# A change to a kernel

A Trainium2 kernel in Tile. Each change is traced through the code before it is run; then its result is given, and at the end why.

## The inputs

From the reference program:

~~~python
D_MODEL = 1024
BATCH = 1
SEQ = 1024
DEPTH = 1
HEAD_DIM = 64
HEADS_PER_GROUP = 4
DILATED_GROUPS = ((128, 1), (512, 4), (2048, 16))
N_GROUPS = len(DILATED_GROUPS)
N_ATTN_HEADS = N_GROUPS * HEADS_PER_GROUP
ATTN_WIDTH = N_ATTN_HEADS * HEAD_DIM
ATTN_OUT_WIDTH = HEADS_PER_GROUP * HEAD_DIM
ROT_DIM = HEAD_DIM // 4
ROPE_THETA = 500000.0
BLOCK = 128
POOL_WINDOWS = (2, 4, 8, 16)
POOL_GROUP_WIDTH = 128
POOL_WIDTH = len(POOL_WINDOWS) * POOL_GROUP_WIDTH
N_BRANCHES = 2
IN_WIDTH = 3 * ATTN_WIDTH + POOL_WIDTH + N_BRANCHES * D_MODEL
D_FF = 2816
RMS_EPS = 1e-6
kernel_name = "hybrid_dilated_attn_pool_macaron_block"
_drawn_inputs = setup_inputs
def setup_inputs(seed: int = 0) -> dict:
    key = jax.random.key(seed)
    ks = jax.random.split(key, 20)
    f32 = jnp.float32
    def nrm(k, shape, fan_in):
        return jax.random.normal(k, shape, f32) * (fan_in ** -0.5)
    def gain(k, shape):
        return 1.0 + 0.02 * jax.random.normal(k, shape, f32)
    L = DEPTH
    return {
        "x": jax.random.normal(ks[0], (BATCH, SEQ, D_MODEL), f32),
        "ffn1_norm": gain(ks[1], (L, D_MODEL)),
        "ffn1_w1": nrm(ks[2], (L, D_MODEL, D_FF), D_MODEL),
        "ffn1_w3": nrm(ks[3], (L, D_MODEL, D_FF), D_MODEL),
        "ffn1_w2": nrm(ks[4], (L, D_FF, D_MODEL), D_FF),
        "mix_norm": gain(ks[5], (L, D_MODEL)),
        "w_in": nrm(ks[6], (L, D_MODEL, IN_WIDTH), D_MODEL),
        "w_branch_attn": nrm(ks[7], (L, ATTN_OUT_WIDTH, D_MODEL), ATTN_OUT_WIDTH),
        "w_branch_pool": nrm(ks[8], (L, POOL_WIDTH, D_MODEL), POOL_WIDTH),
        "pool_w": nrm(ks[9], (L, len(POOL_WINDOWS), POOL_GROUP_WIDTH, POOL_GROUP_WIDTH), POOL_GROUP_WIDTH),
        "pool_scale": gain(ks[10], (L, POOL_WIDTH)),
        "w_out": nrm(ks[11], (L, D_MODEL, D_MODEL), D_MODEL),
        "ffn2_norm": gain(ks[12], (L, D_MODEL)),
        "ffn2_w1": nrm(ks[13], (L, D_MODEL, D_FF), D_MODEL),
        "ffn2_w3": nrm(ks[14], (L, D_MODEL, D_FF), D_MODEL),
        "ffn2_w2": nrm(ks[15], (L, D_FF, D_MODEL), D_FF),
        "final_norm": gain(ks[16], (D_MODEL,)),
    }
def setup_inputs(seed=0):
    import zlib
    import numpy as np
    out = dict(_drawn_inputs(seed))
    spreads = {}
    factors = {'ffn1_norm': 6.117,
     'mix_norm': 5.766,
     'pool_scale': 17.093,
     'ffn2_norm': 24.269,
     'final_norm': 8.19}
    for name, (base, spread) in spreads.items():
        noise = np.random.default_rng([zlib.crc32(name.encode()), seed]).standard_normal(out[name].shape)
        drawn = base * np.exp(spread * noise) if base else spread * noise
        out[name] = __import__('jax').numpy.asarray(drawn.astype(out[name].dtype))
    for name, factor in factors.items():
        out[name] = (out[name] * factor).astype(out[name].dtype)
    return out
~~~

## The kernel

This version passes the check below. Parts that the changes do not touch are left out, as marked.

~~~python
import math
from contextlib import ExitStack
import numpy as np
import concourse.bass as bass
import concourse.tile as tile
from concourse import mybir
from concourse._compat import with_exitstack
F32 = mybir.dt.float32
F32R = mybir.dt.float32r
AF = mybir.ActivationFunctionType
OP = mybir.AluOpType
AX = mybir.AxisListType
P = 128
S = 1024
D = 1024
NT = S // P
KT = D // P
DFF = 2816
NFT = DFF // P
EPS = 1e-6
HALF = 512
# ... lines 22 to 36 left out
class Stream:
    def __init__(self, nc, pool):
        self.nc, self.pool = nc, pool
        self.pieces, self.tiles = [], {}
        self.depth = self.n_loaded = self.n_used = self.n_back = self.end = 0
    def load(self):
        while self.n_loaded < min(self.end, self.n_back + self.depth):
# ... lines 44 to 58 left out
    def get(self):
        j = self.n_used
        self.n_used += 1
        return self.tiles.pop(j)
# ... lines 63 to 65 left out
NPAIR = NFT // 2
PAIRS = [slice(j, min(j + 2, NPAIR)) for j in range(0, NPAIR, 2)]
class Product:
    def __init__(self, left, right, loads, drops, to):
        self.left, self.right, self.loads, self.drops, self.to = left, right, loads, drops, to
# ... lines 71 to 79 left out
MIX = []
# ... lines 81 to 85 left out
AHEAD = 4
# ... lines 87 to 119 left out
):
    nc = tc.nc
    ve, ac, gp, pe = nc.vector, nc.scalar, nc.gpsimd, nc.tensor
# ... lines 123 to 125 left out
    keep = ctx.enter_context(sbuf("keep", "right"))
# ... lines 127 to 131 left out
    def tmp(name):
        return keep.tile([P, 1024], F32, tag="tmp", bufs=TMP_BUFS, name=name)
    def row(name):
        return keep.tile([P, 1024], F32, tag="raw", bufs=RAW_BUFS, name=name)
    def h_tile(name):
        return keep.tile([P, D], F32, tag="h", bufs=NT, name=name)
# ... lines 138 to 150 left out
    raws = Stream(nc, keep)
    def ffn_pieces(w1, w3, w2, ahead):
        order = [(j, w, i) for j in range(NPAIR) for w in (w1, w3) for i in range(2)]
        order.sort(key=lambda o: (o[2], o[0]) if o[0] < ahead else (2,))
        spare = lambda j, i: (h_tile,) if ahead == 3 and (j, i) == (0, 1) else ()
        raws.pieces += [(w[2 * j + i], (1024,), *spare(j, i)) for j, w, i in order]
        by = w2.rearrange("(j o p) c -> o p j c", o=2, p=P)
        for m in DOWN:
            for js in PAIRS:
                for k, n in m.loads:
                    raws.pieces.append((by[k][:, js, n * HALF:(n + 1) * HALF], (js.stop - js.start, HALF)))
# ... lines 162 to 178 left out
    for m, pr in enumerate(DOWN):
        for s in range(2):
            if m > 0 and len(pr.right) > 1:
                late_o[m, s] = len(LATE)
                LATE.append(([w_o_block(kn, s) for kn in pr.right[:2]], pr.right[2], 1024))
    late_w = [dram.tile([P, 2, late[2]], F32, name=f"late_w{i}") for i, late in enumerate(LATE)]
    ffn_pieces(w1a, w3a, w2a, 3)
    blocks_of = [mix_blocks(*m) for m in MIX]
    raws.pieces += [b[0] for b in blocks_of[:AHEAD]]
    for q, b in enumerate(blocks_of):
        raws.pieces += b[1:] if q < AHEAD else b
        if 0 < q <= len(LATE):
            raws.pieces += LATE[q - 1][0]
    raws.end = len(raws.pieces)
    ffn_pieces(w1b, w3b, w2b, 2)
    inv = {}
    def squares(t, out):
        inv[t] = small.tile([P, 2], F32, tag="nst", name=f"nst_{t}")
        ac.activation(out, h[t], AF.Square, accum_out=inv[t][:, 0:1])
    def inverse(t):
        st = inv[t]
        ve.tensor_scalar(st[:, 0:1], st[:, 0:1], 1.0 / D, EPS, op0=OP.mult, op1=OP.add)
        gp.tensor_tensor(st[:, 1:2], st[:, 0:1], mhalf, op=OP.pow)
    def scaled(t, out, gain):
        ve.scalar_tensor_tensor(out, h[t], inv.pop(t)[:, 1:2], gain, op0=OP.mult, op1=OP.mult)
    def scaled_part(t, c, gain):
        ve.scalar_tensor_tensor(h[t][:, c], h[t][:, c], inv[t][:, 1:2], gain[:, c], op0=OP.mult, op1=OP.mult)
    def norm_rows(t, gain, name, alloc=row):
        y = alloc(f"hn_{name}{t}")
        squares(t, y)
        inverse(t)
# ... lines 210 to 212 left out
    LOWS, HIGHS = slice(0, HALF), slice(HALF, S)
    def sums_of_x(pool, name, order, **kw):
        return {
            s: tuple(pool.tile([P, 4, HALF], F32R, name=f"x{part}_{s}_{name}", **kw) for part in ("hi", "lo"))
            for s in order
        }
    class Sevens:
        def __init__(self, name, X, fw, fs=None):
            self.name, self.X, self.fw, self.fs = name, X, fw, fs or fw
            self.n_lo = 0
        def half_tile(self, tag, n):
            return self.fs.tile([P, HALF], F32, tag=tag, bufs=4, name=f"{tag}_{self.name}{n}")
# ... lines 225 to 231 left out
        def product(self, p, w, x, start=True):
            hi, lo = self.X[x]
            for k in range(4):
                r = slice(k * P, (k + 1) * P)
                for q, (a, b) in enumerate(three((w[:, 0, r], w[:, 1, r]), (hi[:, k, :], lo[:, k, :]))):
                    pe.matmul(p, a, b, start=(start and k == 0 and q == 0), stop=(k == 3 and q == 2),
                              skip_group_check=not start)
    ORDER = (1, 6, 2, 7, 5, 4, 3)
    class Quad:
        def __init__(self, sv, n):
            self.sv, self.n = sv, n
            self.a = []
            self.bank, self.w = {}, {}
        def get(self):
            r = raws.get()
            self.a += [r[:, :HALF], r[:, HALF:]]
        def operand(self, m, eng=None):
            if not self.a or (m not in (1, 2) and len(self.a) == 2):
                self.get()
            a11, a12 = self.a[:2]
            a21, a22 = self.a[2:] or (None, None)
            n, half_tile = self.n, self.sv.half_tile
            if m == 1:
                src = a11
            elif m == 2:
                src = a12
            elif m == 4:
                src = a22
            elif m == 6:
                self.s1 = half_tile("s", f"{n}1")
                ve.tensor_tensor(self.s1, a21, a22, op=OP.add)
                self.s2 = half_tile("s", f"{n}2")
                ve.tensor_tensor(self.s2, self.s1, a11, op=OP.subtract)
                src = self.s2
            elif m == 7:
                src = half_tile("s", f"{n}3")
                ve.tensor_tensor(src, a11, a21, op=OP.subtract)
            elif m == 5:
                src = self.s1
            else:
                src = half_tile("s", f"{n}4")
                ve.tensor_tensor(src, a12, self.s2, op=OP.subtract)
            self.w[m] = self.sv.split(src, f"{n}{m}", eng)
        def run(self, m, back=True):
            if m not in self.w:
                self.operand(m)
            w, n = self.w.pop(m), self.n
            x = {1: "b11", 2: "b21", 3: "b22", 4: "t4", 5: "t1", 6: "t2", 7: "t3"}[m]
            key = {1: "x", 2: "x", 5: "v", 3: "v"}.get(m, m)
            if m not in (2, 3):
                self.bank[key] = bank("mm" if key in ("x", "v") else "acc", f"u_{self.sv.name}{n}{m}")
            self.sv.product(self.bank[key], w, x, start=m not in (2, 3))
            if m == 3 and back:
                raws.back(2)
            return self.bank[key]
    class Rows:
        def __init__(self, X, what, src, t, tag="acc"):
            q = t % 4
            self.hi, self.lo = (v[:, :, q * P:(q + 1) * P] for v in X[what])
            p = bank(tag, f"x_{what}_{t}")
            self.p = p.rearrange("p (k q) -> p k q", k=4)
            for k in range(4):
                pe.transpose(self.p[:, k, :], src[:, k * P:(k + 1) * P], ident)
            ac.activation(self.hi, self.p, AF.Copy)
        def lower(self):
            ve.tensor_tensor(self.lo, self.p, self.hi.bitcast(F32), op=OP.subtract)
    class Entry:
        def __init__(self, sv, todo, low, more):
            self.sv, self.todo, self.low, self.more = sv, todo, low, more
            self.banks = {}
        def operand(self, i):
            if i < len(self.todo):
                self.todo[i][0].operand(self.todo[i][1], gp)
        def out(self, i):
            self.todo[i][2](self.todo[i][1], self.banks.pop(i))
        def product(self, i):
            self.banks[i] = self.todo[i][0].run(self.todo[i][1])
        def run(self, high, after, first=0):
            X = self.sv.X
            y = high(4, 1)
            for t in range(4, NT):
                i = first + 2 * (t - 4)
                k = i + 1
                self.product(i)
                if t + 1 < NT:
                    high(t + 1, 0)
                lo = self.low[t - 4]
                b11, b21, b12, b22 = lo[:, LOWS], lo[:, HIGHS], y[:, LOWS], y[:, HIGHS]
                s = Rows(X, "b22", b22, t)
                t1, t3 = b11, b21
                t2, t4 = (self.sv.half_tile("s", f"{n}_{t}") for n in ("t2", "t4"))
                ve.tensor_tensor(t1, b12, b11, op=OP.subtract)
                ve.tensor_tensor(t2, b22, t1, op=OP.subtract)
                ve.tensor_tensor(t4, t2, b21, op=OP.subtract)
                gp.tensor_tensor(t3, b22, b12, op=OP.subtract)
                s.lower()
                self.operand(i + 2)
                self.out(i)
                self.product(k)
                self.operand(k + 2)
                rs = [Rows(X, what, src, t) for what, src in (("t1", t1), ("t2", t2), ("t4", t4), ("t3", t3))]
                if t + 1 < NT:
                    y = high(t + 1, 1)
                for r in rs:
                    r.lower()
                self.out(k)
                after(t)
                if t >= NT - 2:
                    self.more(t - NT + 2)
    class Pair:
        def __init__(self, sv, j, sums, spare=False):
            self.sv, self.j, self.sums = sv, j, sums
            self.place_of = h_tile if spare else tmp
            self.u2 = (lambda n: h_tile(f"u2_{n}")[:, :HALF]) if spare else (lambda n: sv.half_tile("u", n))
            self.y = []
            self.A, self.B = Quad(sv, f"{j}a"), Quad(sv, f"{j}b")
            self.u = {}
        def place(self, row, cols):
            while len(self.y) <= row:
                self.y.append(self.place_of(f"y_{self.sv.name}{self.j}_{len(self.y)}"))
            return self.y[row][:, cols]
        def a(self, m):
            self.a_out(m, self.A.run(m))
        def b(self, m):
            self.b_out(m, self.B.run(m))
        def a_out(self, m, p):
            lows, highs = slice(0, HALF), slice(HALF, S)
            u2 = self.place(0, highs)
            if m == 1:
                ac.activation(u2, p, AF.Copy)
            elif m == 6:
                ve.tensor_tensor(u2, p, u2, op=OP.add)
            elif m == 2:
                ac.activation(self.place(0, lows), p, AF.Silu)
            elif m == 7:
                ve.tensor_tensor(self.place(1, lows), p, u2, op=OP.add)
# ... lines 368 to 378 left out
        def b_out(self, m, p):
# ... lines 380 to 389 left out
            elif m == 7:
                u[3] = self.sv.half_tile("u", f"{j}3")
                ve.tensor_tensor(u[3], p, u[2], op=OP.add)
            elif m == 5:
                c = self.sv.half_tile("u", f"{j}4")
# ... lines 395 to 405 left out
        def finish(self, place=None):
            for _ in self.parts(place):
                pass
        def parts(self, place=None):
            j, y = self.j, self.y
            lows, highs = slice(0, HALF), slice(HALF, S)
            a11, a21, a12, a22 = (y[0][:, lows], y[0][:, highs], y[1][:, lows], y[1][:, highs])
            def spill(m, src):
                nc.sync.dma_start(self.sums[m][j // 2][:, j % 2, :], src)
            both = (place or row)(f"gb_{self.sv.name}{j}")
            spill(2, a11)
            spill(3, a22)
            ve.tensor_tensor(both, y[0], y[1], op=OP.add)
            spill(4, both[:, lows])
            spill(1, both[:, highs])
            yield
            ve.tensor_tensor(a21, a21, a11, op=OP.subtract)
            ve.tensor_tensor(a12, a12, a22, op=OP.subtract)
            spill(6, a12)
            spill(5, a21)
            e = both[:, lows] if place else self.sv.half_tile("u", f"{j}5")
# ... lines 427 to 447 stand in the diff
        with tc.manual_schedule():
            items = [(w, m, out) for w, out in ((end.A, end.a_out), (end.B, end.b_out)) for m in ORDER]
            n = len(items)
            res = []
            for k, (w, m, out) in enumerate(items):
                if k + 2 < n:
                    items[k + 2][0].operand(items[k + 2][1])
                if k == 7:
                    d.load(0, tmp)
                    d.load(1, row)
                if k == n - 4:
                    d.sums_w(0)
                if k == n - 2:
                    raws.back(2)
                    d.sums_w(1)
                res.append(w.run(m, k < n - 1))
                if k == n - 1:
                    d.dp = room()
                    d.load(2)
                    d.begin(0)
                if k > 0:
                    items[k - 1][2](items[k - 1][1], res[k - 1])
            d.begin(1)
            end.b_out(ORDER[-1], res[-1])
        return d
    def spilled(name):
        return [
            [dram.tile([P, js.stop - js.start, HALF], F32, name=f"gs_{name}{m}_{js.start}") for js in PAIRS]
            for m in range(7)
        ]
    class Down:
        def __init__(self, name, sums, half_tile, pair):
            self.name, self.sums, self.half_tile = name, sums, half_tile
            self.parts = pair.parts(self.place)
            self.steps = [(m, s) for m in range(len(DOWN)) for s in range(len(PAIRS))]
            self.held, self.g, self.ops, self.banks = {}, {}, {}, {}
            self.n_lo = 0
            self.right = {}
# ... lines 486 to 490 left out
        def load(self, i, alloc=None):
            alloc = alloc or (tmp if i > 3 else lambda n: self.dp.tile([P, 1024], F32, tag="g", bufs=2, name=n))
            m, s = self.steps[i]
            g = alloc(f"g_{self.name}{i}").rearrange("p (a c) -> p a c", a=2)[:, :self.size(i)]
            nc.sync.dma_start(g, self.sums[DOWN[m].left][s])
            self.g[i] = g
        def split(self, side, srcs, n):
            hi, lo = (
                self.dp.tile([P, 2, HALF], F32R, tag=f"{side}{part}", bufs=3, name=f"{side}{part}_{self.name}{n}")
# ... lines 500 to 505 left out
            for src in srcs:
# ... lines 507 to 509 left out
                for q in range(n if eng is gp else 1):
                    o = slice(q, q + 1) if eng is gp else slice(0, n)
# ... lines 512 to 515 left out
        def sums_w(self, i):
            m, s = self.steps[i]
            pr = DOWN[m]
            for kn in pr.loads:
                self.held[kn, s] = raws.get()
# ... lines 521 to 525 left out
            for a in range(self.size(i)):
                t = self.half_tile("s", f"w{i}_{a}").rearrange("p (a c) -> p a c", a=1)
                ve.tensor_tensor(t, self.held[x, s][:, a:a + 1], self.held[y, s][:, a:a + 1], op=op)
                self.right[i].append(t)
        def begin(self, i):
# ... lines 531 to 533 left out
            w = self.split("b", self.right.pop(i), i)
            for kn in DOWN[m].drops:
                del self.held[kn, s]
            raws.back(len(DOWN[m].drops))
            self.ops[i] = (self.split("a", [self.g.pop(i)], i), w)
        def multiply(self, i, t):
            m, s = self.steps[i]
            if m not in self.banks:
                self.banks[m] = [bank(("mm", "acc")[m % 2], f"d_{self.name}{m}_{q}") for q in range(4)]
            (a, w), size = self.ops[i], self.size(i)
            ts = slice(t * P, (t + 1) * P)
            for j in range(size):
                first, last = s == 0 and j == 0, s == len(PAIRS) - 1 and j == size - 1
                for q, (l, r) in enumerate(three(tuple(v[:, j, ts] for v in a), tuple(v[:, j, :] for v in w))):
                    pe.matmul(self.banks[m][t], l, r, start=(first and q == 0), stop=(last and q == 2))
# ... lines 549 to 552 left out
        def run(self, pool, after, tick=None):
            def half_tile(tag, n):
                return pool.tile([P, HALF], F32, tag=tag, bufs=4, name=f"{tag}_{self.name}{n}")
            self.half_tile = half_tile
            n = len(self.steps)
            done = []
            for i, (m, s) in enumerate(self.steps):
                if i < n - 2:
                    for t in range(4):
                        self.multiply(i, t)
                if i == n - 1:
                    for t in range(4):
                        self.multiply(i - 1, t)
                        self.multiply(i, t)
                        self.add(m, t)
                        after(m, t)
                if done:
                    self.add(*done[0])
                    after(*done.pop(0))
                if s == len(PAIRS) - 1:
                    done = [(m, t) for t in range(4)]
                self.ops.pop(i - 1, None)
                if m == len(DOWN) - 1 and tick is None:
                    raws.depth = max(3, len(PAIRS) + 1 - s)
                if i == 1:
                    next(self.parts, None)
                if i + 3 < n:
                    self.load(i + 3)
                if i + 2 < n:
                    self.begin(i + 2)
                if i == 0:
                    next(self.parts)
                if tick is not None:
                    tick(i)
# ... lines 587 to 593 left out
    X = sums_of_x(scope.enter_context(sbuf("x1")), "f1", SUMS)
    for t in range(NT):
        h.append(h_tile(f"x{t}"))
# ... lines 597 to 599 left out
    gain_row = keep.tile([P, D], F32, tag="gain", bufs=1, name="gain_ffn1")
    square = row("square")
    columns_tile = tmp("columns")
    columns = columns_tile.rearrange("p (k c) -> p k c", k=KT)
    def load_all():
        nc.scalar.dma_start(ident, c_ident)
        load_rows(0, 1, 2, 3)
        raws.depth = 2
        raws.load()
        load_rows(4)
        raws.depth = 3
        raws.load()
        load_rows(5)
        raws.depth = 4
        raws.load()
        load_rows(6, 7)
        raws.depth = 6
        raws.load()
    def pre_run(sv, todo, first, low):
        return Entry(sv, [(*((q.A, m, q.a_out), (q.B, m, q.b_out))[k],) for q, m in todo for k in range(2)], low,
                     lambda n: first.A.operand((6, 7)[n]))
    def begin_up1():
        load_all()
        idle = bank("mm", "idle")
        def keep_on(n):
            for _ in range(n):
                pe.matmul(idle[:, :P], ones, ones, start=True, stop=True)
        def widen(b):
            k = slice(4 * b, 4 * b + 4)
            ve.tensor_copy(columns[:, k], gain1[:, k, None].to_broadcast([P, 4, P]))
        def gains(b):
            p = bank("acc", f"gain{b}")
            for k in range(4):
                pe.transpose(p[:, k * P:(k + 1) * P], columns[:, 4 * b + k], ident)
            return p
        r = {}
# ... lines 636 to 642 stand in the diff
        inverse(0)
        g = [gains(b) for b in range(2)]
# ... lines 645 to 672 stand in the diff
        squares(4, square2)
        for t in (0, 1):
            rows(t, "b21", HIGHS)
        entry.product(1)
        entry.out(0)
        entry.operand(2)
        entry.operand(3)
        inverse(4)
        r[0].lower()
        for t in (2, 3):
            rows(t, "b21", HIGHS)
            r[t - 1].lower()
        entry.product(2)
        entry.out(1)
        squares(5, square2)
        r[3].lower()
        entry.product(3)
        entry.operand(4)
        entry.out(2)
        entry.operand(5)
        entry.out(3)
        def high(t, part):
            if part == 0:
                inverse(t)
                return
            scaled(t, h[t], gain_row)
            return h[t]
        def after(t):
            if t + 2 < NT:
                squares(t + 2, square2)
            if t == 5:
# ... lines 704 to 710 stand in the diff
    def down_room(name):
        return dstack.enter_context(sbuf(f"down_{name}"))
    def room1():
        scope.close()
        X_mix.update(sums_of_x(mstack.enter_context(sbuf("xa")), "mix", ("b21", "b11")))
        return down_room("f1")
    def load_residual():
        for t in range(NT):
            h[t] = h_tile(f"h{t}")
            nc.scalar.dma_start(h[t], x[t * P:(t + 1) * P, :])
        gains_of.append(load_gain(mix_norm, "mix"))
    def load_small():
# ... lines 723 to 725 left out
    with sbuf("up1", "right") as fp:
        sv1 = Sevens("f1", X, fp)
        with tc.manual_schedule():
            begun = begin_up1()
        down = up(sv1, sums, load_residual, "f1", room1, begun)
    raws.depth = RAW_BUFS
    qk_dram = [dram.tile([2, 2, HD, S], F32, name=f"qk{u}") for u in range(HPAIRS * GROUPS)]
    rot_dram = [[dram.tile([2, 2, 2, 16, HALF], F32, name=f"rot{u}_{n}") for n in range(2)]
# ... lines 734 to 750 left out
    class Mix:
        def __init__(self, sv, q):
            self.kind, self.g, self.hp = MIX[q]
            self.q = q
            self.quad = Quad(sv, f"m{q}")
            self.order = self.g if self.kind in ("qk", "v") else 0
            self.y, self.then = [], None
        def place(self, row_, half):
            while len(self.y) <= row_:
                n = f"y_m{self.q}_{len(self.y)}"
                early = self.q < 2 and not self.y
                self.y.append(fm.tile([P, S], F32, tag="y", bufs=2, name=n) if early else h_tile(n))
            return by_tiles(self.order, self.y[row_], half)
        def out(self, m, p):
            p = from_bank(self.order, p)
            gate = self.kind == "gate"
            if m == 1:
                ac.activation(self.place(0, 1), p, AF.Copy)
            elif m == 6:
                u2 = self.place(0, 1)
                ve.tensor_tensor(u2, p, u2, op=OP.add)
            elif m == 2:
                ac.activation(self.place(0, 0), p, AF.Sigmoid if gate else AF.Copy)
            elif m == 7:
                ve.tensor_tensor(self.place(1, 0), p, self.place(0, 1), op=OP.add)
            else:
                if m == 5:
                    c = self.place(1, 1)
                    ve.tensor_tensor(c, p, self.place(1, 0), op=OP.add)
                elif m == 4:
                    c = self.place(1, 0)
                    ve.scalar_tensor_tensor(c, p, -1.0, c, op0=OP.mult, op1=OP.add)
                else:
                    c = self.place(0, 1)
                    ve.tensor_tensor(c, p, c, op=OP.add)
                if gate:
                    self.then = c
        def activate(self):
            if self.then is not None:
                ac.activation(self.then, self.then, AF.Sigmoid)
                self.then = None
        def finish(self):
            return {"qk": self.rotate, "v": self.turn, "pool": self.window, "gate": self.store}[self.kind]()
# ... lines 794 to 798 left out
        def rotate(self):
# ... lines 800 to 809 left out
            ro = tmp(f"ro{u}").rearrange("p (a c) -> p a c", a=2)
# ... lines 811 to 822 left out
        def turn(self):
            yield 1
            for hp in range(HPAIRS):
                u = hp * GROUPS + self.g
                parts = [keep.tile([P, S], F32R, tag="h", bufs=NT, name=f"v{u}_{part}") for part in range(2)]
                for b in range(2):
                    p = bank("acc", f"tv{u}_{b}")
# ... lines 830 to 832 left out
                    hi, lo = (v[:, b * HALF:(b + 1) * HALF] for v in parts)
# ... lines 834 to 837 left out
                for part, v in enumerate(parts):
                    nc.sync.dma_start(v_dram[u][:, part], v.bitcast(F32))
        def window(self):
            yield 1
            for a in range(2):
                g, y = self.g + a, self.y[a]
                w = POOL_WINDOWS[g]
                two = [tmp(f"pw{g}_{j}") for j in range(1 if g == 0 else 2)]
# ... lines 846 to 861 left out
                for c in (LOWS, HIGHS):
# ... lines 863 to 867 left out
                for c in (LOWS, HIGHS):
                    p = bank("acc", f"pm{g}_{len(ps)}")
                    for q, (l, r) in enumerate(three(w_parts, (hi[:, c], lo[:, c]))):
                        pe.matmul(p, l, r, start=(q == 0), stop=(q == 2))
                    ps.append(p)
# ... lines 873 to 877 left out
                for part, v in enumerate((hi, lo)):
                    nc.sync.dma_start(pool_dram[g][:, part], v.bitcast(F32))
    pool_w_in = []
    def load_pool_w():
        pool_w_in.append(fm.tile([P, 2, HALF], F32R, tag="y", bufs=2, name="pool_w"))
# ... lines 883 to 887 left out
    def split_late(i):
        pieces, op, n = LATE[i]
        flat = [raws.get() for _ in pieces]
# ... lines 891 to 893 left out
        if op is None:
            hi = keep.tile([P, 1024], F32R, tag="tmp", bufs=TMP_BUFS, name=f"late_hi{i}")[:, :n]
        else:
            hi = flat[1].bitcast(F32R)
            for c in (LOWS, HIGHS):
# ... lines 899 to 907 left out
        for part, v in enumerate((hi, lo)):
            nc.sync.dma_start(late_w[i][:, part], v.bitcast(F32))
        raws.back(len(pieces))
    ring = {}
    def load_ring(u, tile):
        ring[u] = []
        for a in range(2):
            y, hi = tile(F32, f"qk{u}_{a}_in"), tile(F32R, f"qk{u}_{a}_hi")
# ... lines 916 to 920 left out
            ring[u].append((hi, y.bitcast(F32R), y))
    def split_ring(u, n):
        hi, lo, y = ring[u][n // 2]
        c = (LOWS, HIGHS)[n % 2]
# ... lines 925 to 933 left out
        return keep.tile([P, S], F32R, tag="h", bufs=NT, name=name)
    def row_part(name):
        return keep.tile([P, S], F32R, tag="raw", bufs=RAW_BUFS, name=name)
    v_of = {}
    def load_values(u, tile=part_tile):
        v_of[u] = [tile(f"v{u}_{part}_in") for part in range(2)]
        for part, v in enumerate(v_of[u]):
# ... lines 941 to 951 left out
    items = [(q, m) for q in range(len(MIX)) for m in ORDER if q >= AHEAD or m not in (1, 2)]
    def mix_operand(k):
        if k < len(items):
            q, m = items[k]
            if q == len(mixes):
                mixes.append(Mix(svm, q))
            mixes[q].quad.operand(m, None if k > 1 else gp)
    entry = Entry(svm, [(q.quad, m, q.out) for j in (0, 2) for m in (1, 2) for q in mixes[j:j + 2]], h[:4],
                  mix_operand)
    with sbuf("steps1", "right") as pool:
# ... lines 962 to 965 left out
        def load_rope():
            given.append(own_row("rope")[:, :768].rearrange("p (i c) -> p i c", i=GROUPS * NT))
# ... lines 968 to 974 left out
        def make_table(g, tag):
            tab = own_row(f"table{g}").rearrange("p (s c) -> p s c", s=2)
            for s in range(2):
                p = bank(tag, f"table{g}_{s}")
# ... lines 979 to 983 left out
        def rows_first(t, tag):
            rs = [Rows(X_mix, "b11", h[t][:, LOWS], t, tag), Rows(X_mix, "b21", h[t][:, HIGHS], t, tag)]
            for r in rs:
                r.lower()
        def after1(m, t):
            if m == len(DOWN) - 3:
                nc.sync.dma_start(h_dram[0][t], h[t])
                squares(t, own_row(f"square{t}"))
            elif m == len(DOWN) - 1:
                nc.sync.dma_start(h_dram[0][4 + t], h[4 + t])
                if t < 3:
                    rows_y[4 + t] = tmp(f"hn_mix{4 + t}")
                    squares(4 + t, rows_y[4 + t])
                if 0 < t < 3:
                    inverse(3 + t)
        def scale_in_place(t):
            scaled(t, h[t], gains_of[0])
        tasks = {
# ... lines 1002 to 1008 left out
            31: [(inverse, 0)],
            32: [(inverse, 1), (scale_in_place, 0)],
            33: [(inverse, 2), (scale_in_place, 1), (rows_first, 0, "mm")],
            34: [(inverse, 3), (scale_in_place, 2), (rows_first, 1, "mm")],
            35: [(scale_in_place, 3), (rows_first, 2, "mm")],
            37: [(rows_first, 3, "acc")],
            39: [(entry.operand, 0), (entry.operand, 1)],
# ... lines 1016 to 1019 left out
        raws.load()
        with tc.manual_schedule():
            down.run(pool, after1, tick)
    dstack.close()
    X_mix.update(sums_of_x(mstack.enter_context(sbuf("xb")), "mix", ("b22", "t2", "t3", "t1", "t4")))
    def high_mix(t, part):
        if part == 0:
            if t > 5:
                inverse(t)
# ... lines 1029 to 1031 left out
    def after_mix(t):
        if t == 4:
            rows_y[7] = tmp("hn_mix7")
            squares(7, rows_y[7])
    with tc.manual_schedule():
        entry.run(high_mix, after_mix)
        later, results = [], {}
        load_table(0)
        for k in range(len(items) + 4):
            if k - 1 in results and items[k - 1][1] == 1:
                mixes[items[k - 1][0]].out(1, results.pop(k - 1))
            mix_operand(k + 2)
            if k - 2 in range(len(items)):
                mixes[items[k - 2][0]].activate()
            if k < len(items):
                q, m = items[k]
                results[k] = mixes[q].quad.run(m)
                if m == 7 and 0 < q <= len(LATE):
                    later.append([k + 1, split_late(q - 1)])
            if k - 1 in results:
                q, m = items[k - 1]
                mixes[q].out(m, results.pop(k - 1))
                if m == 3:
                    later.append([k, mixes[q].finish()])
            for job in list(later):
                if job[0] <= k:
                    wait = next(job[1], 0)
# ... lines 1059 to 1067 left out
            if k == len(items) - 12:
                later.append([k, first_ring()])
            if k == len(items) - 4:
# ... lines 1071 to 1083 left out
    def open_w_o():
        wo_pools.append(wo.enter_context(sbuf(f"wo{len(wo_pools)}", "right")))
# ... lines 1086 to 1095 left out
    def first_w_o():
        x, y, how = DOWN[0].right
        for st in range(2):
            a, b = (load_block(kn, st, tmp, f"w_o_in{st}_{n}") for n, kn in enumerate((x, y)))
            for _ in range(3):
# ... lines 1101 to 1112 left out
    def split_whole(i, eng):
        w, src = w_o_tile(i), w_o_in.pop(i)
        ac.activation(w[:, 0], src, AF.Copy)
        for q in range(2 if eng is gp else 1):
            c = slice(q, q + 1) if eng is gp else slice(0, 2)
# ... lines 1118 to 1120 left out
    slots = [(hp, g, i) for hp in range(HPAIRS) for g in ((0, 1, 2), (1, 2, 0))[hp] for i in range(NT)]
# ... lines 1122 to 1127 left out
    st_dram = [[dram.tile([S, 4], F32, name=f"st{hp}_{g}") for g in range(GROUPS)] for hp in range(HPAIRS)]
# ... lines 1129 to 1133 left out
        by = d.rearrange("(b p r) c -> b p r c", b=2, r=4)
# ... lines 1135 to 1170 left out
    def factor_rows(hp, g, half):
        p = bank("mm", f"fa{hp}_{g}_{half}")
# ... lines 1173 to 1177 left out
    def blocks(g, i):
        return 1 if tokens(g, i)[2] is None else 2
    T = {}
    def scores(s):
# ... lines 1182 to 1185 left out
        ps = [bank("mm", f"s{s}_{a}")[:, :n * P] for a in range(2)]
        (qhi, qlo, _), (khi, klo, _) = ring[u]
        for j, (l, r) in enumerate(three((qhi, qlo), (khi, klo))):
# ... lines 1189 to 1192 left out
    def masked(s):
# ... lines 1194 to 1197 left out
        p = d.pop("s")
        if g == 0:
            st = stats[hp][:, 0, i, :]
        else:
            if i == 0:
                own_stats[hp, g] = att_small.tile([P, NT, 4], F32, name=f"own_stats{hp}_{g}")
# ... lines 1204 to 1210 left out
    def exponents(s):
        hp, g, i = slots[s]
        d = T[s]
        st, e = d.pop("st"), d["e"]
# ... lines 1215 to 1223 left out
    def trans_p(q):
        tiles, n = pair(q)
        banks = [bank("acc", f"tp{q}_{j}") for j in range(-(-n // HALF))]
        tp[q] = []
        for s, c0, w in tiles:
            p = banks[c0 // HALF][:, c0 % HALF:c0 % HALF + w] if n <= HALF else banks[s % 2][:, :w]
            e = T[s].pop("e").rearrange("p a c -> p (a c)")
            for j in range(w // P):
                pe.transpose(p[:, j * P:(j + 1) * P], e[:, j * P:(j + 1) * P], ident)
            tp[q].append((p, c0, w))
        if n <= HALF:
            tp[q] = [(banks[0][:, :n], 0, n)]
    def split_p(q):
        tiles, n = pair(q)
        hi = a2.tile([P, 2 * HALF], F32R, tag="ehi", name=f"ehi{q}")
        lo = a2.tile([P, 2 * HALF], F32R, tag="elo", name=f"elo{q}")
        todo = tp.pop(q)
# ... lines 1241 to 1248 left out
    def values(q):
        both = bank("acc", f"o{q}")
        for s in (2 * q, 2 * q + 1):
# ... lines 1252 to 1255 left out
            pt = d.pop("pt")
# ... lines 1257 to 1266 left out
    def gather(s):
        hp, g, i = slots[s]
        p = T.pop(s)["o"]
        t0, step, _ = tokens(g, i)
        cols = slice(t0, t0 + step * (P - 1) + 1, step)
        if i == 0:
            own[hp, g] = sums_o.tile([P, S], F32, tag="o", bufs=HPAIRS * GROUPS, name=f"o{hp}_{g}")
# ... lines 1274 to 1277 left out
    def combine(hp, half, adds, lower):
        c = (LOWS, HIGHS)[half]
# ... lines 1280 to 1285 left out
        if half == 0:
            att_parts[hp] = [part_tile(f"att{hp}_{part}") for part in range(2)]
# ... lines 1288 to 1295 left out
    def branch(n):
# ... lines 1297 to 1305 left out
        for j, (a, b) in enumerate(todo):
            pe.matmul(p, a, b, start=(j == 0), stop=(j == 11))
            if j == 11:
                ends.append((n, p))
# ... lines 1310 to 1312 left out
    def end_branches():
        while ends:
            n, p = ends.pop(0)
# ... lines 1316 to 1319 left out
            if half == 1:
                stores.append((by_pool[d], gb))
# ... lines 1322 to 1324 left out
    def send():
        while stores:
            nc.sync.dma_start(*stores.pop())
# ... lines 1328 to 1333 left out
    def load_ya(j):
        late["ya"].append((tmp if j < 3 else row)(f"ya{j}").bitcast(F32R).rearrange("p (q d c) -> p q d c", q=2, d=2))
# ... lines 1336 to 1348 left out
    def merge(k):
# ... lines 1350 to 1358 left out
        for j, (a, b) in enumerate(todo):
            pe.matmul(p, a, b, start=(j == 0), stop=(j == 5))
        t = merge_in.pop(k)
        ve.tensor_tensor(t[:, 0], t[:, 0], p, op=OP.mult)
        if (half, d % 2) not in merged:
            merged[half, d % 2] = late["merged"].tile([P, 4, HALF], F32, name=f"merged{half}_{d % 2}")
# ... lines 1365 to 1367 left out
    def advance(gen, n=1):
        for _ in range(n):
            next(gen, None)
# ... lines 1371 to 1387 left out
    with tc.manual_schedule():
# ... lines 1389 to 1392 left out
        factors = [make_factors(hp, eng) for hp, eng in enumerate((gp, ve))]
        combines = [[combine(hp, half, adds, lower) for half in range(2)]
                    for hp, (adds, lower) in enumerate((((gp, gp), gp), ((gp, ve), ve)))]
        splits = {}
        for q in range(N // 2):
# ... lines 1398 to 1400 left out
            if q > 0:
                trans_p(q - 1)
                splits[q - 1] = split_p(q - 1)
                next(fill, None)
                if q % 4 != 3:
                    next(fill, None)
# ... lines 1407 to 1436 left out
        next(fill, None)
# ... lines 1438 to 1442 left out
        next(fill, None)
# ... lines 1444 to 1447 left out
        for n in range(8):
            advance(combines[1][n // 4])
            if n != 3:
                next(fill, None)
# ... lines 1452 to 1457 left out
    assert next(fill, None) is None
    left_b.close()
    x2, m1 = ExitStack(), ExitStack()
    late["wc"] = ctx.enter_context(sbuf("wc2"))
    late["xa"] = x2.enter_context(sbuf("x2a"))
    late["merged"] = m1.enter_context(sbuf("merged"))
    gain2 = load_gain(ffn2_norm, "ffn2")
    op = wo.enter_context(sbuf("ops", "right"))
    X2 = {}
    fs = ExitStack()
    sv2 = Sevens("f2", X2, late["wc"])
    def reload(t):
        h[t] = h_tile(f"h{t}_again")
        nc.sync.dma_start(h[t], h_dram[0][t])
    sums = spilled("f2")
    def room2():
        x2.close()
        return down_room("f2")
    pairs = [Pair(sv2, j, sums) for j in range(2)]
    entry2 = pre_run(sv2, [(q, m) for q in pairs for m in (1, 2)], pairs[0], h)
    rows_y = {}
    LEFT = {
        0: ((0, 0), (1, 1), OP.add), 1: ((1, 0), (1, 1), OP.add), 2: ((0, 0),), 3: ((1, 1),),
        4: ((0, 0), (0, 1), OP.add), 5: ((1, 0), (0, 0), OP.subtract), 6: ((0, 1), (1, 1), OP.subtract),
    }
    STEPS = 2 * len(DOWN)
    ops, banks = {}, {}
    def scratch(n):
        return op.tile([P, D], F32, tag="sum", bufs=2, name=n)
    lefts = {}
    def sum_o(i):
        m, st = divmod(i, 2)
        left = LEFT[DOWN[m].left]
        srcs = [merged[b][:, 2 * st:2 * st + 2] for b in left[:2]]
# ... lines 1492 to 1499 left out
    def lo_o(i):
        hi, lo = ops[i]
        ve.tensor_tensor(lo, lefts.pop(i), hi.bitcast(F32), op=OP.subtract)
# ... lines 1503 to 1505 left out
    def multiply_o(i, t):
        m, st = divmod(i, 2)
        if m not in banks:
            banks[m] = [bank(("acc", "mm")[m % 2], f"wo{m}_{q}") for q in range(4)]
        w, ts = w_o_parts[i], slice(t * P, (t + 1) * P)
        for j in range(2):
            for q, (l, r) in enumerate(three(tuple(v[:, j, ts] for v in ops[i]), tuple(w[:, v, j] for v in range(2)))):
# ... lines 1513 to 1528 left out
    def rows_first2(t):
        return [Rows(X2, "b11", h[t][:, LOWS], t), Rows(X2, "b21", h[t][:, HIGHS], t)]
# ... lines 1531 to 1535 left out
    with tc.manual_schedule():
# ... lines 1537 to 1563 left out
        X2.update(sums_of_x(late["xa"], "f2", ("b21", "b11")))
# ... lines 1565 to 1577 left out
        for t in range(4):
            add_o(m - 2, t)
            nc.sync.dma_start(h_dram[1][t], h[t])
            squares(t, tmp(f"square_{t}"))
        inverse(0)
        lo_o(STEPS - 2)
        inverse(1)
        scaled2(0)
        hi_o(STEPS - 1)
        inverse(2)
        scaled2(1)
        inverse(3)
# ... lines 1590 to 1593 left out
        raws.end = len(raws.pieces)
        raws.depth = 4
        raws.load()
# ... lines 1597 to 1600 left out
        r.append(rows_first2(2))
        step_o(STEPS - 3, range(2, 4))
        lower(r[2])
        r.append(rows_first2(3))
# ... lines 1605 to 1607 left out
        entry2.operand(0)
        entry2.operand(1)
        for t in range(4):
# ... lines 1611 to 1614 left out
            if t < 3:
                rows_y[4 + t] = tmp(f"hn_f2_{4 + t}")
                squares(4 + t, rows_y[4 + t])
            if t > 0:
                inverse(3 + t)
# ... lines 1620 to 1623 left out
        sv2.fs = fs.enter_context(sbuf("fs2", "right"))
        X2.update(sums_of_x(x2.enter_context(sbuf("x2b")), "f2", ("t2", "t3", "t1", "t4", "b22")))
        raws.depth = 5
        raws.load()
        def high2(t, part):
            if part == 0:
                if t > 6:
                    inverse(t)
                return
            if t > 4:
                scaled2(t)
            return rows_y[t]
        def after_o(t):
            if t == 4:
                rows_y[7] = row("hn_f2_7")
                squares(7, rows_y[7])
        entry2.run(high2, after_o)
    raws.depth = 6
    raws.load()
    def load_residual2():
        for t in range(NT):
# ... lines 1645 to 1651 stand in the diff
    def own_row(n):
        return pool.tile([P, D], F32, tag="row", bufs=2, name=n)
    def after2(m, t):
        if m != len(DOWN) - 3 and m != len(DOWN) - 1:
            return
        if m == len(DOWN) - 1:
            t += 4
        rows = slice(t * P, (t + 1) * P)
        if t < NT - 1:
            nc.sync.dma_start(out[rows, :], norm_rows(t, final_gain, "n4", own_row if t < 4 else row))
            return
        y = row("hn_last")
# ... lines 1664 to 1675 left out
    with sbuf("steps2", "right") as pool:
        raws.load()
        with tc.manual_schedule():
            down.run(pool, after2)
    dstack.close()
def _constants():
# ... lines 1682 to 1694 left out
    for g in range(GROUPS):
        for i in range(NT):
            t0, step, _ = tokens(g, i)
            rope[:, g * NT + i] = table[t0 + step * np.arange(P)]
    cnt = np.zeros((1, 4, 16), f)
    for g, w in enumerate(POOL_WINDOWS):
# ... lines 1701 to 1705 left out
def _layout(i):
    a = {k: np.asarray(v) for k, v in i.items()}
# ... lines 1708 to 1719 left out
    for hp in range(HPAIRS):
        for g in range(GROUPS):
# ... lines 1722 to 1724 left out
            qkv.append(rows.transpose(1, 0, 2))
# ... lines 1726 to 1740 left out
def kernel(**inputs):
# ... lines 1742 to 1746 left out
    for name in _ORDER:
        v = np.ascontiguousarray(given[name])
        arrays[f"in_{name}_dram"] = v
        args.append(nc.dram_tensor(f"in_{name}_dram", v.shape, mybir.dt.from_np(v.dtype), kind="ExternalInput").ap())
    args.append(nc.dram_tensor("out_0_dram", (S, D), F32, kind="ExternalOutput").ap())
# ... lines 1752 to 1755 left out
~~~

## The check

Each version is built for the chip and then run in the instruction-level simulator with its race detector on. The run must end, and the outputs must be finite and agree with the reference within bounds. A version can fail by a data race, a semaphore race, a deadlock, NaN or inf, wrong values, a read of memory that it has not written, or a refusal by the build. The simulator fills memory that was never written with NaN and refuses most reads of bytes that still belong to an earlier tile. Tile gives a tile its slot at its first write; tiles of one tag take their slots in the order in which the code first writes them, while other ready work may be reordered; a deadlock over slots is found when the kernel is built. The race detector takes semaphore waits and drains, with what follows from them, as order. Queue order serves between TensorE's matmuls and transposes, except in the row-tile case below; on another engine it does not order a compute instruction's write after an earlier compute instruction's read, whatever the distance. It also counts as data races, when nothing orders them, two engines on one PSUM bank and 32-partition quadrant, reads included; two matmuls from different row tiles of one tiling mode into one bank and quadrant; and two Pool instructions in which different Q7 cores both read or both write the same 16 partitions, the cores being counted from each operand's start partition. A wait on an engine's compute instruction covers its earlier compute instructions. Most reads of SBUF or PSUM bytes last written under another tensor's name are refused, padding included.

## Change 1, to the kernel above

~~~diff
--- before.py
+++ after.py
@@ -427,21 +427,44 @@
             ve.tensor_tensor(e, a11, a22, op=OP.add)
             spill(0, e)
     def up(sv, sums, between, name, room, begun):
-        for j in range(NPAIR - 1):
-            ms = [m for m in ORDER if j not in begun or m not in (1, 2)]
-            q = begun.pop(j, None) or Pair(sv, j, sums)
-            for m in ms:
+        with tc.manual_schedule():
+            last = ORDER[-1]
+            items = [(q, w, m, out) for q in begun for w, out in ((q.A, q.a_out), (q.B, q.b_out))
+                     for m in ORDER if m not in (1, 2)]
+            then = Pair(sv, len(begun), sums)
+            ahead = [(w, m) for _, w, m, _ in items] + [(then.A, m) for m in ORDER[:2]]
+            parts, res = [], []
+            for k, (q, w, m, out) in enumerate(items):
+                ahead[k + 2][0].operand(ahead[k + 2][1])
+                res.append(w.run(m))
+                if m == last:
+                    raws.depth = 6 if q is not begun[-1] else 4
+                if k > 0:
+                    p, _, m, out = items[k - 1]
+                    out(m, res[k - 1])
+                    for g in parts:
+                        next(g, None)
+                    if p is not q:
+                        parts.append(p.parts())
+            out = items[-1][3]
+            out(last, res[-1])
+            for g in parts:
+                for _ in g:
+                    pass
+            begun[-1].finish()
+        for j in range(len(begun), NPAIR - 1):
+            q, then = then or Pair(sv, j, sums), None
+            for m in ORDER:
                 q.a(m)
-            raws.depth = 6 if begun else 4
             if j == NPAIR - 2:
                 between()
-            for m in ms[:-2]:
+            for m in ORDER[:-2]:
                 q.b(m)
             if j == NPAIR - 2:
                 end = Pair(sv, NPAIR - 1, sums)
                 for m in ORDER[:2]:
                     end.A.operand(m)
-            for m in ms[-2:]:
+            for m in ORDER[-2:]:
                 q.b(m)
             q.finish()
         d = Down(name, sums, sv.half_tile, end)
@@ -636,7 +659,7 @@
         def rows(t, what, c):
             scaled_part(t, c, gain_row)
             r[t] = Rows(X, what, h[t][:, c], t)
-        keep_on(16)
+        keep_on(12)
         widen(0)
         squares(0, square)
         widen(1)
@@ -645,28 +668,28 @@
         keep_on(2)
         ve.tensor_copy(gain_row[:, LOWS], g[0])
         squares(1, square)
+        squares(2, square)
         rows(0, "b11", LOWS)
         inverse(1)
-        squares(2, square)
         keep_on(2)
+        inverse(2)
+        squares(3, square)
         rows(1, "b11", LOWS)
         r[0].lower()
-        inverse(2)
-        squares(3, square)
-        keep_on(4)
+        keep_on(3)
         rows(2, "b11", LOWS)
+        inverse(3)
         r[1].lower()
-        inverse(3)
-        ve.tensor_copy(gain_row[:, HIGHS], g[1])
+        keep_on(3)
         pairs = [Pair(sv1, j, sums, j == 2) for j in range(3)]
         entry = pre_run(sv1, [(q, m) for m in (1, 2) for q in pairs[:2]] + [(pairs[2], m) for m in (1, 2)],
                         pairs[0], h[:4])
         entry.operand(0)
-        keep_on(4)
         rows(3, "b11", LOWS)
         r[2].lower()
-        keep_on(3)
+        keep_on(2)
         r[3].lower()
+        ve.tensor_copy(gain_row[:, HIGHS], g[1])
         entry.product(0)
         entry.operand(1)
         square2 = columns_tile
@@ -704,7 +727,7 @@
                 raws.depth = 8
                 raws.load()
         entry.run(high, after, 4)
-        return dict(enumerate(pairs))
+        return pairs
     sums = spilled("f1")
     mstack, dstack = ExitStack(), ExitStack()
     X_mix = {}
@@ -1645,7 +1668,7 @@
             h[t] = h_tile(f"h{t}_last")
             nc.scalar.dma_start(h[t], h_dram[1][t])
         gains_of.append(load_gain(final_norm, "final"))
-    down = up(sv2, sums, load_residual2, "f2", room2, dict(enumerate(pairs)))
+    down = up(sv2, sums, load_residual2, "f2", room2, pairs)
     fs.close()
     raws.depth = RAW_BUFS
     final_gain = gains_of[1]
~~~

### Trace

1. Hunks in order.
 - `up`: the pairs in `begun` leave the common loop and run in one `manual_schedule` loop, with operands two ahead, each `out` one item late, and `parts()` of a finished pair stepped inside the next pair. It touches tags "s", "u", "tmp", "raw", "h" (pair 2's rows in f1), the split operands, PSUM tags "mm"/"acc", DRAM `sums` and `raws.depth`.
 - `up`, rest: pairs from `len(begun)` on run as before, the first being `then`, whose A operands 1 and 6 are already made.
 - `begin_up1`: `keep_on` counts shrink; `squares`/`inverse` and the HIGHS gain copy move.
 - `begin_up1` returns the list `pairs`; the f2 call passes `pairs`.

2. Start-up hunk: does a read precede a moved write? `inverse(1)` still follows `squares(1, square)`, `inverse(2)` follows `squares(2, square)`, and `inverse(3)` comes before `rows(3, "b11", LOWS)`. The copy into `gain_row[:, HIGHS]` now follows `r[3].lower()`. Every HIGHS user printed in this function, `rows(t, "b21", HIGHS)` and the whole-row `scaled(t, h[t], gain_row)` in `high`, comes later, and the `rows` before it pass LOWS. That closes it.

3. Does the longer life of bank `g[1]` overfill "acc"? `g[0]` ends with the LOWS copy. Live "acc" banks then go g1,r0,r1; after `r[0].lower()` g1,r1,r2; then g1,r2,r3. The peak is three, or four if g0 has not yet ended when r0 and r1 are taken. `self.banks[m] = [bank(...) for q in range(4)]` in `Down` shows four banks per tag. `keep_on` only shortens matmuls whose bank `idle` is not read in the printed lines. Closed.

4. Items of f1: three pairs, each A then B, each (6,7,5,4,3), so n = 30. `ahead` has 32 entries and the largest index is 29+2 = 31. Operands 0 and 1 come from `first.A.operand((6, 7)[n])`. For f2, n = 20 and `ahead` has 22 entries. No index error.

5. Are stream pieces popped in load order? In f1, pieces 0..5 are the first halves of A0,B0,A1,B1,A2,B2, pieces 6..11 their second halves, and 12..15 pair 3. B0's operand 6 (k=3) pops 7, A1's (k=8) pops 8, B1's (k=13) pops 9, A2's (k=18) pops 10, B2's (k=23) pops 11. Then `then.A` pops 12 at k=28 and 13 at k=29. The order agrees.

6. Are they loaded by then? Depth is 8 until k=4, where back(2) raises the limit to 10, covering 8 and 9; then depth is 6. At k=9 the limit is 4+6 = 10; at k=14, 12; at k=19, 14; at k=24, 16. Each load is issued before its pop. In f2 (depth 6) the limits are 8 at k=4, 10 at k=9 and 12 at k=14. Pieces 6 and 7 are popped at k=8 and k=13, and 8 and 9 at k=18 and k=19. Closed.

7. Does the rebinding `p, _, m, out = items[k - 1]` spoil a later use? `if m == last` stands before it, `q` is untouched, and the final call uses `items[-1][3]` and `last`. The last pair gets `begun[-1].finish()`. Every out is called once.

8. PSUM: is m=5 read before m=3 adds into the same "v" bank? m=5 runs, its out is emitted after run(4), and run(3) comes one item later. `start=m not in (2, 3)` keeps the sum. The order holds.

9. "s" slots: A holds s1,s2,s3, then s4. When B makes s1' and s2', s1, s2 and s3 have had their last reads in earlier operand code, so at most s4,s1',s2',s3' live: four of `bufs=4`. "u": e0 is taken while u2_1 lives; u3_1 and u4_1 come later, in B1. Both fit in the printed lines.

10. "raw": `gb` of pair 0 is first written at k=11, before the loads 10 and 11 of k=14. The live set is then 2..5, 8, 9 plus gb, seven. After the k=4 loads, pieces 1..5, 8, 9 already made seven. No new peak appears.

11. "tmp": each pair that is not spare keeps two rows, y0 from its m=1 and y1 from its m=7 (`self.place(1, lows)`). After pair 0's A, live are y_0_0, y_0_1 and y_1_0 (the last from `Entry`). Formerly `q.finish()` of pair 0 came before pair 1's `q.a(7)`, so pair 0's rows had all their reads ahead of y_1_1: three live at once.

12. The new order by hand:
 - k=10: run A1 m=6; out of B0 m=3; `parts.append(p.parts())`.
 - k=11: run A1 m=7; out of A1 m=6; `next(g)` does the first part: spills 2 and 3, `both`, spills 4 and 1, then `yield`.
 - k=12: run A1 m=5; first `out(m, res[k - 1])`, which is A1 m=7 and writes y_1_1; only then `next(g)` does the second part, the subtractions in a21 and a12, their spills and `e`.
 So y_1_1 is first written by VectorE while y_0_0 and y_0_1 still have later VectorE reads: four "tmp" rows live.

13. Is a fourth slot there? The definition of `TMP_BUFS` is left out, so other uses must indicate it. `load_ya` takes `tmp if j < 3 else row`. `d.load(0, tmp)` beside the end pair's two rows is followed by `d.load(1, row)`. `rows_y[7] = tmp("hn_mix7")` waits until t == 4, when hn_mix4 has been read out. In f2, where y_0_0 has been written by that time and hn_f2_5 and hn_f2_6 live, the code takes `row("hn_f2_7")` instead. In f1 `columns`, y_0_0 and y_1_0 make three, and pair 2 is sent to `h_tile`. All of these stop at three, so `TMP_BUFS` = 3 fits every use; four is not excluded by a printed line.

14. With three slots, under `manual_schedule` the write of y_1_1 waits for the release of y_0_0 or y_0_1. That release waits for `ve.tensor_tensor(a21, a21, a11, ...)` and its companions, which stand behind the waiting write on VectorE. Neither can move, and the slot deadlock is found when the kernel is built. Pair 1 against pair 2 in f1 escapes, since pair 2's rows are h tiles. f2 repeats the case with pairs 0 and 1.

15. Could another engine free the slot? The second part's subtractions are `ve` instructions, as is `a_out` for m=7 (`ve.tensor_tensor(self.place(1, lows), p, u2, op=OP.add)`). The Trainium skill describes VectorE's queue as strict FIFO. Only a scheduler free to reorder them would escape, and the new `with tc.manual_schedule()` takes that freedom away.

16. Weighing: indices, pieces, banks and the tags "s", "u" and "raw" close. The one fault found is y_1_1 asking for a fourth "tmp" row one `next(g)` too early. It would hold on every schedule if there are three slots, and would be met at the build. The residual doubt is the unprinted `TMP_BUFS`. The forecast is a deadlock over slots.

Verdict before the run: it deadlocks (chance of passing: 24 in 100).

### Result

The version deadlocked.

~~~text
DeadlockException: Deadlock detected!
Tile y_f11_1_991 (needed by I-992, InstTensorTensor from kernel.py::367) is waiting for a slot of tag 'tmp' of pool 'keep' (bufs=3); all of that tag's slots are held by y_f10_0_346, y_f10_1_788, y_f11_0_407.
If the tiles on a line above must be live at the same time, raise bufs= for their tag or give some of them another tag.
  line 1775, in kernel: with tile.TileContext(nc) as tc:
~~~

## Trying a fix

Steps 12 to 14 found this fault. With `bufs=3`, `y_f11_1_991`, written by I-992, is step 12's y_1_1. The holders `y_f10_0_346` and `y_f10_1_788` await pair 0's second part; `y_f11_0_407` is pair 1's live row. That part must precede `out` for m=7.

~~~diff
--- before.py
+++ after.py
@@ -442,7 +442,7 @@
                 if k > 0:
                     p, _, m, out = items[k - 1]
-                    out(m, res[k - 1])
                     for g in parts:
                         next(g, None)
+                    out(m, res[k - 1])
                     if p is not q:
                         parts.append(p.parts())
~~~

At k=11 the first part now precedes A1's m=6 output, and at k=12 the second precedes m=7. Only finite spills then hold pair 0's two rows, so y_1_1 gets a slot, in f2 as well. The raw and u tiles are requested at the same k, and no stream load moves between them. The remaining risk is a later slot or bank shortage that this deadlock hid. Chance of passing: 80 in 100.

The patched version passed the check.

The run confirms that stepping `parts` before the late `out` frees the row, and that no other shortage was hidden; f2's loop passed with it. The patched version was not run on a chip. It cures the fault. Given up is the order in which `out` empties its bank before the finishing part. Another place to mend is `place_of`, which already gives pair 2 rows from `h_tile`.

## Why change 1 failed

A tile gets its slot at its first write. When all slots of its tag are held, that write waits for a release, and a tile is released only after its last access. Under `manual_schedule` a reader that the code places behind the waiting write on the same engine cannot move ahead of it. Before the change, `q.finish()` emitted every access to pair 0's rows before pair 1's `q.a(m)` asked for its second row.

On a chip. The build stops while the instructions are being ordered, so no program exists and nothing reaches a chip.

The trace in hindsight. Steps 11 and 12 decided it: the row lifetimes and the order at k=10, 11 and 12. The 30 items, the pop indices, the load limits and step 10's seven "raw" tiles hold on a recount; pieces 6 and 7 carry `h_tile` and do not count there. Step 13 inferred three slots for the left-out `TMP_BUFS`, and the message settled it. Step 3 inferred four "acc" banks from `Down`; the patched version keeps the moved gain copy and passes, which supports it. Step 14's deadlock in f2 was never seen alone, since the patched line serves both calls of `up`.

To carry over. When a finishing stage is split and interleaved with the next item's work under a manual schedule, list each tag's live tiles at every new first write. Where the slots are full, check that for some tile that can give way no remaining access stands behind that write on the same engine, or depends on an instruction that does.
